# A change to a kernel

A Trainium2 kernel in raw Bass. Each change is traced through the code before it is run; then its result is given, and at the end why.

## The inputs

From the reference program:

~~~python
D_MODEL = 1024
BATCH = 1
SEQ = 128
DEPTH = 1
DEC_BATCH = 1
DEC_SEQ = 512
PAST_LEN = 128
GRID_W = 64
RMS_EPS = 1e-6
DN_HEADS = 8
DN_DK = 128
DN_DV = 128
DN_WK = DN_HEADS * DN_DK
DN_WV = DN_HEADS * DN_DV
DN_CONV = 3
DN_CHUNK = 64
NA_HEADS = 8
NA_HD = 64
NA_W = NA_HEADS * NA_HD
NA_KR = 8
NA_KC = 16
NA_QCB = 16
NA_SLAB = 32
NA_NCB = GRID_W // NA_QCB
FFN_HIDDEN = -(-8 * D_MODEL // (3 * 256)) * 256
OFF_Z = 2 * DN_WK + DN_WV
OFF_BETA = OFF_Z + DN_WV
OFF_A = OFF_BETA + 2 * DN_HEADS
OFF_NA = OFF_A + 2 * DN_HEADS
OFF_GATE = OFF_NA + 3 * NA_W
N_IN = OFF_GATE + 2 * D_MODEL
kernel_name = 'hybrid_deltanet_natten_dit_step'
_drawn_inputs = setup_inputs
def setup_inputs(seed: int = 0) -> dict:
    key = jax.random.key(seed)
    ks = jax.random.split(key, 26)
    f32 = jnp.float32
    D = D_MODEL
    def nrm(k, shape, s):
        return jax.random.normal(k, shape, f32) * s
    dt = jnp.exp(jax.random.uniform(ks[13], (DEPTH, 2, DN_HEADS), f32, math.log(1e-3), math.log(1e-1)))
    return {
        'x_prompt': nrm(ks[0], (BATCH, SEQ, D), 1.0),
        'x_sample': nrm(ks[1], (DEC_BATCH, DEC_SEQ, D), 1.0),
        'c': nrm(ks[2], (DEC_BATCH, D), 1.0),
        'cache_na_k': nrm(ks[3], (DEC_BATCH, DEPTH, PAST_LEN, NA_HEADS, NA_HD), 1.0),
        'cache_na_v': nrm(ks[4], (DEC_BATCH, DEPTH, PAST_LEN, NA_HEADS, NA_HD), 1.0),
        'state_dn': nrm(ks[5], (DEC_BATCH, DEPTH, 2, DN_HEADS, DN_DK, DN_DV), DN_DK ** -0.5),
        'c_ctx': nrm(ks[6], (D,), 1.0),
        'w_ada': nrm(ks[7], (DEPTH, D, 6 * D), 0.5 * D ** -0.5),
        'b_ada': nrm(ks[8], (DEPTH, 6 * D), 0.02),
        'norm1_g': 1.0 + nrm(ks[9], (DEPTH, D), 0.02),
        'w_in': nrm(ks[10], (DEPTH, D, N_IN), D ** -0.5),
        'dn_conv': nrm(ks[11], (DEPTH, DN_CONV, 2 * DN_WK + DN_WV), DN_CONV ** -0.5),
        'dn_a_log': jnp.log(jax.random.uniform(ks[12], (DEPTH, 2, DN_HEADS), f32, 1.0, 16.0)),
        'dn_dt_bias': dt + jnp.log(-jnp.expm1(-dt)),
        'dn_norm_g': 1.0 + nrm(ks[14], (DEPTH, DN_DV), 0.02),
        'w_pa': nrm(ks[15], (DEPTH, DN_WV, D), DN_WV ** -0.5),
        'na_qnorm_g': 1.0 + nrm(ks[16], (DEPTH, NA_HD), 0.02),
        'na_knorm_g': 1.0 + nrm(ks[17], (DEPTH, NA_HD), 0.02),
        'na_rpb': nrm(ks[18], (DEPTH, NA_HEADS, 2 * NA_KR - 1, 2 * NA_KC - 1), 0.1),
        'w_pb': nrm(ks[19], (DEPTH, NA_W, D), NA_W ** -0.5),
        'w_out': nrm(ks[20], (DEPTH, D, D), D ** -0.5),
        'norm2_g': 1.0 + nrm(ks[21], (DEPTH, D), 0.02),
        'ffn_w1': nrm(ks[22], (DEPTH, D, FFN_HIDDEN), D ** -0.5),
        'ffn_w3': nrm(ks[23], (DEPTH, D, FFN_HIDDEN), D ** -0.5),
        'ffn_w2': nrm(ks[24], (DEPTH, FFN_HIDDEN, D), FFN_HIDDEN ** -0.5),
    }
def setup_inputs(seed=0):
    import zlib
    import numpy as np
    out = dict(_drawn_inputs(seed))
    spreads = {}
    factors = {'cache_na_k': 5.32,
     'cache_na_v': 3.913,
     'state_dn': 6.653,
     'dn_norm_g': 26.873,
     'na_qnorm_g': 8.0,
     'na_knorm_g': 8.21,
     'na_rpb': 64.0,
     'norm2_g': 8.0}
    for name, (base, spread) in spreads.items():
        noise = np.random.default_rng([zlib.crc32(name.encode()), seed]).standard_normal(out[name].shape)
        drawn = base * np.exp(spread * noise) if base else spread * noise
        out[name] = jnp.asarray(drawn.astype(out[name].dtype))
    for name, factor in factors.items():
        out[name] = (out[name] * factor).astype(out[name].dtype)
    return out
~~~

## The kernel

This version passes the check below. Parts that the changes do not touch are left out, as marked.

~~~python
from contextlib import ExitStack
import numpy as np
import concourse.bass as bass
from concourse import mybir
F32 = mybir.dt.float32
ACT = mybir.ActivationFunctionType
ALU = mybir.AluOpType
AX = mybir.AxisListType
ds = bass.ds
P = 128
D = 1024
KD = D // P
CTX, LAT = 128, 512
TOK = LAT + CTX
NT = TOK // P
CT = LAT // P
EPS = 1e-6
H, DK = 8, 128
U = 2 * NT
OFF_Z = 3 * D
OFF_BETA = OFF_Z + D
OFF_NA = OFF_BETA + 4 * H
NA_H, NA_D = 8, 64
NA_W = NA_H * NA_D
OFF_GATE = OFF_NA + 3 * NA_W
FFN = 2816
KF = FFN // P
KP = NA_W // P
GRID_W, ROWS = 64, 8
KR, KC = 8, 16
# ... lines 31 to 55 left out
class Steps:
    def __init__(self, sem, names):
        self.sem, self.names, self.at = sem, names, {n: i + 1 for i, n in enumerate(names)}
        assert len(self.at) == len(names), names
        self.n, self.next = len(names), 0
    def done(self, ins, name):
        assert self.names[self.next % self.n] == name, (self.names[self.next % self.n], name)
        self.next += 1
        ins.then_inc(self.sem, 1)
    def value(self, turn, name):
        return (turn + 1) * self.n + self.at[name]
def wait_apart(e, passed, *waits):
    values = [value if isinstance(value, int) else e.to_reg(value) for _, value in waits]
    e.wait_ge(passed, 1)
    for (sem, _), value in zip(waits, values):
        e.wait_ge(sem, value)
# ... lines 72 to 82 left out
def act_steps():
    names = ["decay", "silu q", "silu k", "silu v", "square", "norm", "kq", "k rows", "L diag", "L pairs", "P5", "Y5", "P6", "Y6"]
    for s in range(NT):
        if s:
            names += [f"qs {s} {d}" for d in "fb"]
# ... lines 88 to 93 stand in the diff
    for n in (1, 2, 3, 4):
        names += [f"P{n}", f"X{n}", f"XT{n}"]
# ... lines 96 to 102 left out
UNITS = [(hh, c) for hh in range(2) for c in range(NT)]
NU = len(UNITS)
# ... lines 105 to 126 left out
def build(nc, A):
    top = ExitStack()
    with top:
        def sb(name, shape, stack=top):
            return stack.enter_context(nc.sbuf_tensor(name, shape, F32))
        def sem(name):
            return top.enter_context(nc.semaphore(name))
# ... lines 134 to 141 left out
        xT = sb("xT", [P, KD, TOK])
        hT = sb("hT", [P, KD, TOK])
        oT = sb("oT", [P, H, TOK])
# ... lines 145 to 150 stand in the diff
        w_in = A["w_in"][0].rearrange("(k p) n -> p k n", p=P)
        w_ada = A["w_ada"][0].rearrange("(k p) n -> p k n", p=P)
# ... lines 153 to 157 left out
        vec_out = sem("vec_out")
# ... lines 159 to 179 left out
        strip = {k: sem(f"strip_{k}") for k in "qkvz"}
# ... lines 181 to 186 stand in the diff
        pe_dn = Steps(sem("pe_dn"), pe_steps())
# ... lines 188 to 200 stand in the diff
        nss_done = sem("nss_done")
# ... lines 202 to 207 left out
        pe_na = Steps(sem("pe_na"), pe_na_steps())
        act_na = Steps(sem("act_na"), act_na_steps())
# ... lines 210 to 219 stand in the diff
        sq2_done = sem("sq2_done")
# ... lines 221 to 227 left out
        pe_f1 = Steps(sem("pe_f1"), ["a0", "b0", "a1", "b1"])
        act_f1 = Steps(sem("act_f1"), ["a0", "a1"])
        dve_f1 = Steps(sem("dve_f1"), ["h0", "h1"])
        ld_f2 = [sem(f"ld_f2{i}") for i in range(2)]
        pe_f2 = Steps(sem("pe_f2"), ["m0", "m1", "turn 0", "turn 1"])
        dve_f2 = Steps(sem("dve_f2"), ["x0", "x1"])
        act_f2 = Steps(sem("act_f2"), ["y0", "y1"])
# ... lines 235 to 239 left out
        WA = sb("WA", [P, 4, KD, P], work)
        start = work.enter_context(ExitStack())
        xin = sb("xin", [P, NT, D], start)
        rows = sb("rows", [P, 2, P], start)
# ... lines 244 to 292 left out
        orm = sb("orm", [P, NT], dn)
# ... lines 294 to 300 stand in the diff
        nrms = sb("nrms", [P, 2, NT, NA_H], na)
        nrn = sb("nrn", [P, 2, NT, NA_H], na)
        ngain = sb("ngain", [P, 2, NA_D], na)
        ck = sb("ck", [P, NA_W], na)
        cv = sb("cv", [P, NA_W], na)
        win = sb("win", [P, CT, 3 * KC], na)
        bias = sb("bias", [P, 2, ROWS, 3 * KC], na)
# ... lines 308 to 321 left out
        na.close()
        work.close()
        late = top.enter_context(ExitStack())
        act = sb("act", [P, KF, TOK], late)
# ... lines 326 to 331 stand in the diff
        dg2 = sb("dg2", [P, NT, P], late)
        xo = sb("xo", [P, 2, TOK], late)
# ... lines 334 to 336 left out
        SEG = ((0, LAT), (LAT, CTX))
        def wide(w):
            return w[:, :, :, :].rearrange("p s k c -> p (s k c)").rearrange("p (k c) -> p k c", k=KD)
# ... lines 340 to 342 left out
        def _(e):
            e.dma_start(sq_c[:, :, :], A["squares"].rearrange("p (a b) -> p a b", a=6)).then_inc(ld_const, 16)
            e.dma_start(lv_c[:, :, :], A["levels"].rearrange("p (a b) -> p a b", b=32)).then_inc(ld_const, 16)
            e.dma_start(rows[0:48, 0, :], A["b_ada"][0].rearrange("(r c) -> r c", c=P)).then_inc(ld_vec, 16)
            e.dma_start(rows[48:56, 0, :], A["norm1_g"][0].rearrange("(r c) -> r c", c=P)).then_inc(ld_vec, 16)
            e.dma_start(rows[56:64, 0, :], A["norm2_g"][0].rearrange("(r c) -> r c", c=P)).then_inc(ld_vec, 16)
            e.dma_start(rows[64:65, 0, :], A["dn_norm_g"]).then_inc(ld_vec, 16)
            e.dma_start(rows[65:73, 0, :], A["c"][0].rearrange("(r c) -> r c", c=P)).then_inc(ld_vec, 16)
            e.dma_start(rows[73:81, 0, :], A["c_ctx"].rearrange("(r c) -> r c", c=P)).then_inc(ld_vec, 16)
            e.dma_start(rows[0:72, 1, :], A["dn_conv"][0].rearrange("t (r c) -> (t r) c", c=P)).then_inc(ld_vec, 16)
            for t in range(NT):
                src = A["x_sample"][0, t * P:(t + 1) * P, :] if t < CT else A["x_prompt"][0]
# ... lines 355 to 360 left out
            with e.Fori(1, 4) as i:
                for s in range(4):
                    if s % 2 == 0:
                        e.wait_ge(ada_mm, i * 2 + (s // 2 - 1))
                    e.dma_start(WA[:, s, :, :], w_ada[:, :, ds((i * 4 + s) * P, P)]).then_inc(ld_wa[s], 16)
            for kind in "qkv":
                off = "qkv".index(kind) * D
                e.dma_start(W[:, slot[kind], :, :], w_in[:, :, off:off + P]).then_inc(ld_w[kind], 16)
            def head(h, more):
                for d in range(2):
                    e.wait_ge(pe_dn.sem, pe_dn.value(h - 1, f"ks {NT - 1} b"))
                    e.wait_ge(dve_dn.sem, dve_dn.value(h - 1, f"S {NT - 2} b"))
                    e.dma_start(S[:, d, :], A["state_dn"][0, 0, d, ds(h, 1), :, :].rearrange("o k v -> k (o v)")).then_inc(ld_S, 16)
                e.wait_ge(strip["z"], h + 1)
                e.dma_start(W[:, slot["z"], :, :], w_in[:, :, ds(OFF_Z + h * P, P)]).then_inc(ld_w["z"], 16)
                if more:
                    for kind in "qkv":
                        off = "qkv".index(kind) * D
                        e.wait_ge(strip[kind], h + 1)
                        e.dma_start(W[:, slot[kind], :, :], w_in[:, :, ds(off + (h + 1) * P, P)]).then_inc(ld_w[kind], 16)
# ... lines 381 to 399 stand in the diff
            e.dma_start(rpb_dram[0:1, 32:32 + NA_H * RPB], A["na_rpb"][0].rearrange("h a b -> (h a b)").unsqueeze(0)).then_inc(rpb_pad, 16)
            e.wait_ge(rpb_pad, 48)
            shifted = rpb_dram[0:1, 31:32]
            shifted = bass.AP(shifted.tensor, shifted.offset, [[2 * KC - 1, NA_H * (2 * KR - 1)], [-1, KC], [1, 3 * KC]])
            e.dma_start(rpb_rows_dram[:, :].rearrange("c (r x) -> r c x", x=3 * KC), shifted).then_inc(rpb_rows, 16)
            e.wait_ge(dve_dn.sem, dve_dn.value(H - 1, "o out"))
# ... lines 406 to 419 stand in the diff
                    e.dma_start(bias[r * KC:(r + 1) * KC, hh, :, :], src.rearrange("c (r x) -> c r x", r=ROWS)).then_inc(ld_bias[hh], 16)
            for hh in range(2):
                bias_in(0, hh)
            e.wait_ge(proj_out, 3 * NT)
# ... lines 424 to 433 stand in the diff
            def pair(p, more):
                following = e.snap(p + 1) if more else None
                e.wait_ge(dve_na.sem, dve_na.value(p, "k rows"))
                e.dma_start(A["new_k"][0, 0].rearrange("t h d -> t (h d)")[:, ds(p * P, P)], krow_n[:, CT, :]).then_inc(st_k, 16)
                if more:
                    for hh in range(2):
                        e.wait_ge(pool_na.sem, pool_na.value(p, f"bias {hh}"))
                        bias_in(following, hh)
            with e.Fori(0, KP - 1) as p:
                pair(p, True)
# ... lines 444 to 456 stand in the diff
                e.dma_start(W[:, i, :, :], wo[:, :, (4 + i) * P:(5 + i) * P]).then_inc(ld_o[i], 16)
            f1 = [A[w][0].rearrange("(k p) n -> p k n", p=P) for w in ("ffn_w1", "ffn_w3")]
            f2 = A["ffn_w2"][0].rearrange("(k p) n -> p k n", p=P)
            def ffn_in(f, i):
                e.dma_start(W[:, i, :, :], f1[i % 2][:, :, ds((2 * f + i // 2) * P, P)]).then_inc(ld_f[i], 16)
# ... lines 462 to 486 left out
        def _(e):
# ... lines 488 to 532 left out
            def strip_mm(kind, k, h1):
                if k == 0:
                    e.wait_ge(ld_w[kind], h1 * 16)
                for b, (a, n) in enumerate(SEG):
                    m = e.matmul(ps[:, b, 0:n], W[:, slot[kind], k, :], hT[:, k, a:a + n], start=k == 0, stop=k == KD - 1, skip_group_check=True)
                if k == KD - 1:
                    m.then_inc(strip[kind], 1)
            e.wait_ge(vec_out, 1)
            for kind, before in (("q", None), ("k", "q"), ("v", "k")):
                if before:
# ... lines 543 to 563 stand in the diff
                for d in range(2):
                    e.matmul(ps[:, 2 + d, :], sq_c[:, (GT, LT)[d], :], gm[:, d * NT:d * NT + CT, :], start=True, stop=True)
# ... lines 566 to 572 stand in the diff
                wait(act_dn, "square")
                for w in range(2):
                    for t in range(NT):
                        m = e.matmul(ps[:, 7, 256 + w * NT + t:257 + w * NT + t], sqkq[:, t, w, :], sq_c[:, ONE, 0:1], start=True, stop=True, skip_group_check=True)
# ... lines 577 to 581 left out
                wait(act_dn, "silu v")
                for w in range(2):
                    for t in range(NT):
                        at = 1 + t * P + (t == CT)
                        src = kq[:, t, 0, :] if w == 0 else conv[:, 2, at:at + P]
# ... lines 587 to 607 stand in the diff
                    else:
                        wait(act_dn, "P5")
# ... lines 610 to 630 stand in the diff
                wait(pool_dn, "A")
# ... lines 632 to 660 left out
                filler(zfill, 99)
                wait(act_dn, f"v {NT - 1} f")
                for s in (0, 2):
                    for n in (s, s + 1):
# ... lines 665 to 672 stand in the diff
                wait(dve_dn, "o normed")
                for t in range(NT):
                    dst = ps[:, 2, t * P:(t + 1) * P] if t < CT else ps[:, 3, 0:P]
                    m = e.transpose(dst, osum[:, t, :], IDN)
                pe_dn.done(m, "turn o")
            with e.Fori(0, H - 1) as h:
                head(h, True)
# ... lines 680 to 695 stand in the diff
            def pair(p):
                def wait(steps, name, turn=p):
                    e.wait_ge(steps.sem, steps.value(turn, name))
                def score(i):
# ... lines 700 to 702 left out
                    if i >= 2:
                        wait(dve_na, f"max {i - 2}")
# ... lines 705 to 710 left out
                wait(dve_na, "k rows")
                wait(act_na, "T lat", p - 1)
                wait(dve_na, "T ctx", p - 1)
                wait(act_na, "out", p - 1)
# ... lines 715 to 725 left out
                for i, (hh, c) in enumerate(UNITS):
# ... lines 727 to 736 left out
                    wait(act_na, f"PT {i}")
# ... lines 738 to 744 left out
            def product(bank, w, k_n, x, wait_k=None):
                for k in range(k_n):
                    if wait_k:
                        e.wait_ge(wait_k, k + 1)
                    for b, (a, n) in enumerate(SEG):
                        m = e.matmul(ps[:, bank + b, 0:n], w[:, k, :], x[:, k, a:a + n], start=k == 0, stop=k == k_n - 1, skip_group_check=True)
# ... lines 751 to 765 stand in the diff
                    e.wait_ge(ld_o[i], j * 16 + 16)
                    e.wait_ge(dve_wo.sem, dve_wo.value(j - 1, f"x{i}"))
                    pe_wo.done(product(2 * i, W[:, i, :, :], KD, yT), f"o{i}")
# ... lines 769 to 777 left out
            e.sem_inc(pe_f1.sem, 4)
# ... lines 779 to 802 left out
        def _(e):
# ... lines 804 to 834 left out
            e.activation(sp[:, 1, :, :], sp[:, 2, :, :], ACT.Ln, bias=1.0).then_inc(ba_act, 1)
# ... lines 836 to 841 left out
            for n in range(6):
                kind, d = (EG, EG, EK, EK, GL, GL)[n], n % 2
                src = ps[:, 2, n * 40:(n + 1) * 40].rearrange("p (t h) -> p t h", h=H)
                m = e.activation(pu[:, :, kind, d, :].rearrange("p h t -> p t h"), src, ACT.Exp)
            m.then_inc(prm_done, 1)
            def raw_out(kind, h1):
                j = "qkv".index(kind)
# ... lines 849 to 857 stand in the diff
                    e.wait_ge(steps.sem, steps.value(turn, name))
# ... lines 859 to 894 left out
                for q in (2, 3):
                    m = e.activation(LNTd[q * 32:q * 32 + 32, :, q * 32:q * 32 + 32], LNT[q * 32:q * 32 + 32, :, q * 32:q * 32 + 32], ACT.Copy)
                act_dn.done(m, "L diag")
                for p, c, u in ((0, 32, 0), (64, 96, 0), (32, 0, NT), (96, 64, NT)):
# ... lines 899 to 915 stand in the diff
                        for d in range(2):
# ... lines 917 to 934 left out
                e.wait_ge(strip["z"], h + 2)
# ... lines 936 to 938 left out
                wait(pe_dn, "ada rows")
                wait(pe_dn, "ada", h - 1)
# ... lines 941 to 946 left out
                act_dn.done(e.activation(orm[:, :], oss[:, :], ACT.Sqrt, bias=epsc[:, 0:1], scale=1.0 / DK), "o norm")
# ... lines 948 to 953 stand in the diff
            e.wait_ge(dve_dn.sem, dve_dn.value(H - 1, "o out"))
            e.wait_ge(pe_dn.sem, pe_dn.value(H - 1, "turn o"))
            e.wait_ge(pool_dn.sem, pool_dn.value(H - 1, "A"))
            for j in range(3):
                for t in range(NT):
                    n = j * NT + t
                    e.wait_ge(proj_mm, n + 1)
                    e.activation(qkv[:, j, t, :], ps[:, n % 4, :], ACT.Copy).then_inc(proj_out, 1)
# ... lines 962 to 966 left out
                if j < 2:
                    e.wait_ge(nss_done, NT * (j + 1))
                    e.activation(nrms[:, j, :, :], nss[:, j, :, :], ACT.Sqrt, bias=epsc[:, 0:1], scale=1.0 / NA_D).then_inc(nrms_done, 1)
            e.wait_ge(ld_nc, 80)
            e.wait_ge(proj_out, 3 * NT)
            e.sem_inc(act_na.sem, act_na.n)
            def pair(p):
                def wait(steps, name, turn=p):
                    e.wait_ge(steps.sem, steps.value(turn, name))
# ... lines 976 to 981 left out
                for i in range(NU + 1):
                    if i < NU:
                        _, _, (lo, hi) = key_tiles(UNITS[i][1])
                        wait(dve_na, f"-max {i}")
# ... lines 986 to 993 left out
                wait(pe_na, f"PV {NU - 1}")
# ... lines 995 to 999 left out
            e.wait_ge(act_na.sem, act_na.value(KP - 1, "out"))
            e.wait_ge(dve_na.sem, dve_na.value(KP - 1, f"P {NU - 1}"))
            e.wait_ge(st_v, 16)
# ... lines 1003 to 1015 stand in the diff
            e.wait_ge(ss2_mm, 1)
            e.activation(ss2[:, :], ps[:, 0, 0:NT], ACT.Sqrt, bias=epsc[:, 0:1], scale=1.0 / D).then_inc(rms2_done, 1)
# ... lines 1018 to 1022 left out
            e.sem_inc(act_f1.sem, 2)
# ... lines 1024 to 1029 left out
            e.sem_inc(act_f2.sem, 2)
# ... lines 1031 to 1041 left out
        def _(e):
# ... lines 1043 to 1092 left out
            def head(h, more):
                def wait(steps, name, turn=h):
                    e.wait_ge(steps.sem, steps.value(turn, name))
                def done(m, name):
                    dve_dn.done(m, name)
# ... lines 1098 to 1210 left out
                wait(act_dn, "silu z")
                oh = oT[:, ds(h, 1), :].rearrange("p o c -> p (o c)")
                e.scalar_tensor_tensor(oT[:, ds(h, 1), 0:LAT].rearrange("p o c -> p (o c)"), ps[:, 2, :], cols[:, DNG:DNG + 1], zs[:, 0:LAT], ALU.mult, ALU.mult)
                done(e.scalar_tensor_tensor(oT[:, ds(h, 1), LAT:TOK].rearrange("p o c -> p (o c)"), ps[:, 3, 0:CTX], cols[:, DNG:DNG + 1], zs[:, LAT:TOK], ALU.mult, ALU.mult), "o out")
# ... lines 1215 to 1224 stand in the diff
                    e.wait_ge(nsq_done, n + 1)
                    e.tensor_reduce(nss[:, j, t, :], nsq[:, n % 2, :].rearrange("p (h d) -> p h d", d=NA_D), AX.X, ALU.add).then_inc(nss_done, 1)
# ... lines 1227 to 1234 left out
            e.tensor_scalar(ngain[:, 0, :], ngain[:, 0, :], float(NA_D) ** -0.5, None, ALU.mult).then_inc(ngain_done, 1)
            e.wait_ge(ngain_done, 1)
            e.wait_ge(nrow_done, 2)
            e.sem_inc(dve_na.sem, dve_na.n)
            e.sem_inc(st_k, 16)
            def pair(p):
                def wait(steps, name, turn=p):
                    e.wait_ge(steps.sem, steps.value(turn, name))
                wait(pe_na, "turn", p - 1)
                for j, rows_ in enumerate((qrow, krow_n)):
# ... lines 1245 to 1248 left out
                    src = qkv[:, j, :, ds(p * P, P)].rearrange("p t (h d) -> p t h d", d=NA_D)
# ... lines 1250 to 1254 left out
                for i in range(NU + 1):
                    if i < NU:
                        hh, c = UNITS[i]
                        _, _, (lo, hi) = key_tiles(c)
                        wait_apart(e, ngain_done, (pe_na.sem, pe_na.value(p, f"score {i}")), (pool_na.sem, pool_na.value(p, f"bias {hh}")))
                        add = bm[:, hh, c if c < CT else 0, lo:hi]
                        m = e.tensor_tensor_reduce(Sx[:, i % 2, lo:hi], ps[:, i % 2, lo:hi], add, 1.0, -3.0e38, ALU.add, ALU.max, mx[:, i:i + 1])
                        dve_na.done(m, f"max {i}")
                        wait(dve_na, f"max {i}")
                        dve_na.done(e.tensor_scalar(nmx[:, i:i + 1], mx[:, i:i + 1], -1.0, None, ALU.mult), f"-max {i}")
                    if i:
                        _, _, (lo, hi) = key_tiles(UNITS[i - 1][1])
                        wait(act_na, f"exp {i - 1}")
                        dve_na.done(e.reciprocal(rs[:, i - 1:i], sm[:, i - 1:i]), f"1/sum {i - 1}")
                        wait(dve_na, f"1/sum {i - 1}")
# ... lines 1270 to 1273 left out
            e.tensor_tensor(mods[:, 16:48, :], mods[:, 16:48, :], cols[:, B_ADA + 16:B_ADA + 48].unsqueeze(2).to_broadcast([P, 32, 2]), ALU.add).then_inc(mods_done, 1)
            e.wait_ge(mods_done, 1)
            e.scalar_tensor_tensor(gain2[:, :, :], mods[:, 32:40, :], 1.0, cols[:, N2:N2 + 8].unsqueeze(2).to_broadcast([P, KD, 2]), ALU.add, ALU.mult).then_inc(mods_done, 1)
# ... lines 1277 to 1291 stand in the diff
                    e.wait_ge(pe_wo.sem, pe_wo.value(j, f"o{i}"))
                    for b, (a, n) in enumerate(SEG):
                        x = xT[:, ds(j * 4 + i, 1), a:a + n].rearrange("p o c -> p (o c)")
                        gate = mods[:, ds(j * 4 + i + 16, 1), b]
# ... lines 1296 to 1300 left out
            e.tensor_tensor(dg2[:, :, :], IDN.unsqueeze(1).to_broadcast([P, NT, P]), rn2[:, :].unsqueeze(2).to_broadcast([P, NT, P]), ALU.mult).then_inc(dg2_done, 1)
            e.wait_ge(rstd2_mm, 1)
            e.wait_ge(dve_wo.sem, dve_wo.value(1, "x3"))
            for k in range(KD):
                e.tensor_tensor(hT[:, k, 0:LAT], xT[:, k, 0:LAT], ps[:, 6, :], ALU.mult)
                e.tensor_tensor(hT[:, k, LAT:TOK], xT[:, k, LAT:TOK], ps[:, 7, 0:CTX], ALU.mult).then_inc(xn2_done, 1)
            e.sem_inc(dve_f1.sem, 2)
# ... lines 1308 to 1316 left out
            with e.Fori(0, KD // 2) as n:
                for i in range(2):
                    e.wait_ge(pe_f2.sem, pe_f2.value(n, f"m{i}"))
                    e.wait_ge(pe_f2.sem, pe_f2.value(n - 1, f"turn {i}"))
                    for b, (a, w) in enumerate(SEG):
                        x = xT[:, ds(2 * n + i, 1), a:a + w].rearrange("p o c -> p (o c)")
                        gate = mods[:, ds(2 * n + i + 40, 1), b]
# ... lines 1324 to 1333 left out
                def wait(steps, name, turn=h):
                    e.wait_ge(steps.sem, steps.value(turn, name))
# ... lines 1336 to 1354 left out
            e.wait_ge(act_dn.sem, act_dn.value(H - 1, "ada"))
# ... lines 1356 to 1382 left out
def kernel(**inputs):
# ... lines 1384 to 1388 left out
    A = {n: nc.dram_tensor("in_" + n, a.shape, mybir.dt.from_np(a.dtype), kind="ExternalInput").ap() for n, a in arrays.items()}
    for name, shape in _OUTS:
        A[name] = nc.dram_tensor("out_" + name, shape, F32, kind="ExternalOutput").ap()
# ... lines 1392 to 1394 left out
~~~

## The check

Each version is built for the chip and then run in the instruction-level simulator with its race detector on. The run must end, and the outputs must be finite and agree with the reference within bounds. A version can fail by a data race, a semaphore race, a deadlock, NaN or inf, wrong values, a read of memory that it has not written, or a refusal by the build. The simulator fills memory that was never written with NaN and refuses most reads of bytes that still belong to an earlier tile.

## Change 1, to the kernel above

~~~diff
--- before.py
+++ after.py
@@ -88,6 +88,8 @@
         names += [f"v {s} {d}" for d in "fb"]
         names += [f"state {d}" for d in "fb"] if not s else []
     return names + ["silu z", "ada rows", "o square", "o norm", "ada"]
+NE = 4
+assert NE * (H - 1) * P == 3 * NA_W + 2 * D
 def dve_steps():
     names = ["prm", "taps", "conv q", "conv k", "conv v", "1/norm", "beta", "-beta", "v rows", "kv ctx", "L", "L diag"]
     names += ["P0", "X0", "XT0"]
@@ -145,6 +147,8 @@
         naT = sb("naT", [P, KP, TOK])
         W = sb("W", [P, 4, KD, P])
         ps = top.enter_context(nc.psum_tensor("ps", [P, 8, 512], F32))
+        WE = naT[:, 2:4, :].rearrange("p a c -> p (a c)")[:, 0:D].rearrange("p (k c) -> p k c", k=KD)
+        stage = naT[:, 0:2, :]
         IDN = sq_c[:, ID, :]
         ONES = sq_c[:, ONE, :]
         B_ADA, N1, N2, DNG, CONV = 0, 48, 56, 64, 65
@@ -181,6 +185,11 @@
         raw = {k: sem(f"raw_{k}") for k in "qkv"}
         conv_part = sem("conv_part")
         bk_part = sem("bk_part")
+        ld_e = sem("ld_e")
+        strip_e = sem("strip_e")
+        e_out = sem("e_out")
+        st_e = [sem(f"st_e{i}") for i in range(2)]
+        ext_dram = nc.dram_tensor("ext_dram", (NE * (H - 1), P, TOK), F32)
         ld_S = sem("ld_S")
         st_S = sem("st_S")
         slot = {"q": 0, "k": 1, "v": 2, "z": 3}
@@ -188,13 +197,12 @@
         act_dn = Steps(sem("act_dn"), act_steps())
         dve_dn = Steps(sem("dve_dn"), dve_steps())
         pool_dn = Steps(sem("pool_dn"), POOL_STEPS)
-        ld_nw = [sem(f"ld_nw{j}") for j in range(3)]
+        ld_fq = [sem(f"ld_fq{j}") for j in range(3)]
         ld_nc = sem("ld_nc")
         rpb_pad = sem("rpb_pad")
         rpb_rows = sem("rpb_rows")
         ld_bias = [sem(f"ld_bias{hh}") for hh in range(2)]
         zrow_done = sem("zrow_done")
-        hg_done = sem("hg_done")
         proj_mm = sem("proj_mm")
         proj_out = sem("proj_out")
         nsq_done = sem("nsq_done")
@@ -210,10 +218,11 @@
         dve_na = Steps(sem("dve_na"), dve_na_steps())
         pool_na = Steps(sem("pool_na"), ["bias 0", "bias 1"])
         ld_m = [sem(f"ld_m{i}") for i in range(4)]
+        ld_g = [sem(f"ld_g{i}") for i in range(2)]
         mods_done = sem("mods_done")
-        pe_mg = Steps(sem("pe_mg"), ["gA", "gB", "pA", "pB"])
-        act_mg = Steps(sem("act_mg"), ["gA", "gB"])
-        dve_mg = Steps(sem("dve_mg"), ["yA", "yB", "y"])
+        pe_mg = Steps(sem("pe_mg"), ["pA0", "pB0", "pA1", "pB1"])
+        act_mg = Steps(sem("act_mg"), ["g0", "g1"])
+        dve_mg = Steps(sem("dve_mg"), ["yA0", "yB0", "y0", "yA1", "yB1", "y1"])
         ld_o = [sem(f"ld_o{i}") for i in range(4)]
         pe_wo = Steps(sem("pe_wo"), [f"o{i}" for i in range(4)])
         dve_wo = Steps(sem("dve_wo"), [f"x{i}" for i in range(4)])
@@ -294,7 +303,9 @@
         orn = sb("orn", [P, NT], dn)
         dn.close()
         na = work.enter_context(ExitStack())
-        hG = sb("hG", [P, KD, CT, P], na)
+        fq = WA[:, :, :, :].rearrange("p s k c -> p (s k c)")[:, 0:KP * TOK].rearrange("p (s c) -> p s c", s=KP)
+        fk = W[:, :, :, :].rearrange("p s k c -> p (s k c)")[:, 0:KP * TOK].rearrange("p (s c) -> p s c", s=KP)
+        fv = sb("fv", [P, KP, TOK], na)
         qkv = sb("qkv", [P, 3, NT, NA_W], na)
         nsq = sb("nsq", [P, 2, NA_W], na)
         nss = sb("nss", [P, 2, NT, NA_H], na)
@@ -326,6 +337,9 @@
         yT = act[:, 0:KD, :]
         sg = sb("sg", [P, 2, TOK], late)
         pr = sb("pr", [P, 2, TOK], late)
+        gates = act[:, KD:KD + 4, :].rearrange("p (i g) c -> p i g c", i=2)
+        sgm = act[:, KD + 4:KD + 8, :].rearrange("p (i g) c -> p i g c", i=2)
+        prod = act[:, KD + 8:KD + 12, :].rearrange("p (i g) c -> p i g c", i=2)
         W2 = sb("W2", [P, 2, KF, P], late)
         ss2 = sb("ss2", [P, NT], late)
         rn2 = sb("rn2", [P, NT], late)
@@ -381,19 +395,32 @@
                 for s in range(4):
                     e.wait_ge(pe_dn.sem, pe_dn.value(h - 1, "ada rows"))
                     e.dma_start(WA[:, s, :, :], w_ada[:, :, ds((16 + h * 4 + s) * P, P)]).then_inc(ld_wa[s], 16)
+                def extra_in(j):
+                    e.wait_ge(strip_e, h * NE + (j + 1))
+                    e.dma_start(WE, w_in[:, :, ds(OFF_NA + (h * NE + j) * P, P)]).then_inc(ld_e, 16)
+                def extra_store(j):
+                    e.wait_ge(e_out, h * NE + (j + 2))
+                    e.dma_start(ext_dram[ds(h * NE + j, 1), :, :].rearrange("o p c -> p (o c)"), stage[:, j % 2, :]).then_inc(st_e[j % 2], 16)
+                if more:
+                    extra_in(0)
+                    for j in (1, 2, 3):
+                        extra_in(j)
+                        extra_store(j - 1)
                 for d in range(2):
                     e.wait_ge(act_dn.sem, act_dn.value(h, f"state {'fb'[d]}"))
                     e.dma_start(A["new_state"][0, 0, d, ds(h, 1), :, :].rearrange("o k v -> k (o v)"), Sc[:, d, :]).then_inc(st_S, 16)
+                if more:
+                    extra_store(3)
             e.wait_ge(ada_mm, 9)
             with e.Fori(0, H - 1) as h:
                 head(h, True)
             head(H - 1, False)
+            for i in range(2):
+                e.wait_ge(st_e[i], 16 * NE // 2 * (H - 1) + 16)
+            e.dma_start(fk, ext_dram[KP:2 * KP, :, :].rearrange("s p c -> p s c")).then_inc(ld_fq[1], 16)
+            e.wait_ge(pe_dn.sem, pe_dn.value(H - 1, "ada rows"))
+            e.dma_start(fq, ext_dram[0:KP, :, :].rearrange("s p c -> p s c")).then_inc(ld_fq[0], 16)
             e.wait_ge(st_S, 16 * 2 * H + 32)
-            na_w = w_in[:, :, OFF_NA:OFF_NA + 3 * NA_W]
-            e.wait_ge(pe_dn.sem, pe_dn.value(H - 1, "ada rows"))
-            e.dma_start(wide(WA), na_w[:, :, 0:NA_W]).then_inc(ld_nw[0], 16)
-            e.wait_ge(strip["z"], H + 1)
-            e.dma_start(wide(W), na_w[:, :, NA_W:2 * NA_W]).then_inc(ld_nw[1], 16)
             e.wait_ge(zrow_done, 1)
             e.dma_start(rpb_dram[0:1, 0:32], zrow[:, :]).then_inc(rpb_pad, 16)
             e.dma_start(rpb_dram[0:1, 32 + NA_H * RPB:], zrow[:, :]).then_inc(rpb_pad, 16)
@@ -406,14 +433,13 @@
             e.wait_ge(act_dn.sem, act_dn.value(H - 1, "ada"))
             e.wait_ge(pe_dn.sem, pe_dn.value(H - 1, "turn o"))
             e.wait_ge(pool_dn.sem, pool_dn.value(H - 1, "A"))
+            e.dma_start(fv[:, :, :], ext_dram[2 * KP:3 * KP, :, :].rearrange("s p c -> p s c")).then_inc(ld_fq[2], 16)
             e.dma_start(ck[:, :], A["cache_na_k"][0, 0].rearrange("t h d -> t (h d)")).then_inc(ld_nc, 16)
             e.dma_start(cv[:, :], A["cache_na_v"][0, 0].rearrange("t h d -> t (h d)")).then_inc(ld_nc, 16)
             e.dma_start(win[:, :, :], A["window"].rearrange("p (c x) -> p c x", c=CT)).then_inc(ld_nc, 16)
             e.dma_start(ngain[:, 0, :], A["na_qnorm_g"].partition_broadcast(P).rearrange("p o d -> p (o d)")).then_inc(ld_nc, 16)
             e.dma_start(ngain[:, 1, :], A["na_knorm_g"].partition_broadcast(P).rearrange("p o d -> p (o d)")).then_inc(ld_nc, 16)
             e.wait_ge(rpb_rows, 16)
-            e.wait_ge(proj_mm, NT)
-            e.dma_start(wide(WA), na_w[:, :, 2 * NA_W:3 * NA_W]).then_inc(ld_nw[2], 16)
             def bias_in(p, hh):
                 for r in range(ROWS):
                     src = rpb_rows_dram[:, ds(((2 * p + hh) * (2 * KR - 1) + KR - 1 - r) * 3 * KC, ROWS * 3 * KC)]
@@ -424,10 +450,10 @@
             e.dma_start(A["new_v"][0, 0].rearrange("t h d -> t (h d)"), qkv[:, 2, CT, :]).then_inc(st_v, 16)
             pa_w = A["w_pa"][0].rearrange("(k p) n -> p k n", p=P)
             pb_w = A["w_pb"][0].rearrange("(k p) n -> p k n", p=P)
-            merge_w = ((w_in, OFF_GATE, KD), (w_in, OFF_GATE + D, KD), (pa_w, 0, KD), (pb_w, 0, KP))
-            def merge_in(n, i):
-                w, off, k = merge_w[i]
-                e.dma_start(W[:, i, 0:k, :], w[:, :, ds(off + n * P, P)]).then_inc(ld_m[i], 16)
+            merge_w = ((pa_w, KD), (pb_w, KP)) * 2
+            def merge_in(f, i):
+                w, k = merge_w[i]
+                e.dma_start(W[:, i, 0:k, :], w[:, :, ds((2 * f + i // 2) * P, P)]).then_inc(ld_m[i], 16)
             e.wait_ge(proj_mm, 2 * NT)
             for i in range(4):
                 merge_in(0, i)
@@ -444,13 +470,25 @@
             pair(KP - 1, False)
             e.wait_ge(st_k, 16 * KP + 16)
             e.wait_ge(st_v, 16)
-            with e.Fori(1, KD) as n:
-                for i, name in enumerate(pe_mg.names):
-                    wait_apart(e, zrow_done, (pe_mg.sem, pe_mg.value(n - 1, name)))
-                    merge_in(n, i)
+            def gates_in(f, i):
+                for g in range(2):
+                    src = ext_dram[ds(3 * KP + g * KD + 2 * f + i, 1), :, :].rearrange("o p c -> p (o c)")
+                    e.dma_start(gates[:, i, g, :], src).then_inc(ld_g[i], 16)
+            e.wait_ge(act_na.sem, act_na.value(KP - 1, "out"))
+            e.wait_ge(dve_na.sem, dve_na.value(KP - 1, f"P {NU - 1}"))
+            e.wait_ge(pool_na.sem, pool_na.value(KP - 1, "bias 1"))
+            for i in range(2):
+                gates_in(0, i)
+            with e.Fori(1, KD // 2) as f:
+                for i in range(2):
+                    for n in (2 * i, 2 * i + 1):
+                        wait_apart(e, zrow_done, (pe_mg.sem, pe_mg.value(f - 1, pe_mg.names[n])))
+                        merge_in(f, n)
+                    wait_apart(e, zrow_done, (act_mg.sem, act_mg.value(f - 1, f"g{i}")))
+                    gates_in(f, i)
             wo = A["w_out"][0].rearrange("(k p) n -> p k n", p=P)
             for i, name in enumerate(pe_mg.names):
-                e.wait_ge(pe_mg.sem, pe_mg.value(KD - 1, name))
+                e.wait_ge(pe_mg.sem, pe_mg.value(KD // 2 - 1, name))
                 e.dma_start(W[:, i, :, :], wo[:, :, i * P:(i + 1) * P]).then_inc(ld_o[i], 16)
             for i in range(4):
                 e.wait_ge(pe_wo.sem, pe_wo.value(0, f"o{i}"))
@@ -543,21 +581,36 @@
                     e.wait_ge(raw[before], 1)
                 for k in range(KD):
                     strip_mm(kind, k, 1)
+            e.sem_inc(strip_e, 1)
             e.sem_inc(pe_dn.sem, pe_dn.n)
             def head(h, more):
                 def wait(steps, name, turn=h):
                     e.wait_ge(steps.sem, steps.value(turn, name))
-                fill = [("k", k) for k in range(KD)] + [("v", k) for k in range(KD)] if more else []
+                fill = [(kind, k) for kind in ("k", 1, "v", 2) for k in range(KD)] if more else []
                 zfill = [("z", k) for k in range(KD)]
                 def filler(queue, n=1):
                     for _ in range(min(n, len(queue))):
                         kind, k = queue.pop(0)
                         if k == 0:
                             if kind == "z" and not more:
-                                wait(act_dn, "silu z", h - 1)
+                                e.wait_ge(e_out, h * NE + 1)
+                            elif kind == "v":
+                                e.wait_ge(e_out, h * NE + 3)
+                            elif kind in ("k", "z"):
+                                e.wait_ge(e_out, h * NE + (2 if kind == "k" else 4))
                             else:
-                                e.wait_ge(raw[{"k": "q", "v": "k", "z": "v"}[kind]], h + 2)
-                        strip_mm(kind, k, h + 1 if kind == "z" else h + 2)
+                                e.wait_ge(raw[{1: "k", 2: "v"}[kind]], h + 2)
+                        if kind in (1, 2):
+                            extra_mm(kind, k)
+                        else:
+                            strip_mm(kind, k, h + 1 if kind == "z" else h + 2)
+                def extra_mm(j, k):
+                    if k == 0:
+                        e.wait_ge(ld_e, h * (16 * NE) + 16 * (j + 1))
+                    for b, (a, n) in enumerate(SEG):
+                        m = e.matmul(ps[:, b, 0:n], WE[:, k, :], hT[:, k, a:a + n], start=k == 0, stop=k == KD - 1, skip_group_check=True)
+                    if k == KD - 1:
+                        m.then_inc(strip_e, 1)
                 wait(pool_dn, "g mask")
                 wait(dve_dn, "o out", h - 1)
                 wait(act_dn, "ada", h - 1)
@@ -566,7 +619,7 @@
                     m = e.matmul(ps[:, 4, d * P:(d + 1) * P], sq_c[:, (GT, LT)[d], :], gm[:, d * NT + CT, :], start=True, stop=True, skip_group_check=True)
                 pe_dn.done(m, "dt")
                 if more:
-                    wait(act_dn, "silu z", h - 1)
+                    e.wait_ge(e_out, h * NE + 1)
                     e.wait_ge(raw["v"], h + 1)
                     for k in range(KD):
                         strip_mm("q", k, h + 2)
@@ -587,21 +640,24 @@
                         dst = ps[:, 2 + w, t * P:(t + 1) * P] if t < CT else ps[:, 4, w * P:(w + 1) * P]
                         m = e.transpose(dst, src, IDN)
                 pe_dn.done(m, "turn k v")
-                filler(fill, 3)
+                if more:
+                    e.wait_ge(raw["q"], h + 2)
+                    for k in range(KD):
+                        extra_mm(0, k)
                 wait(act_dn, "L diag")
                 wait(dve_dn, "L diag")
                 for u in range(U):
                     m = e.matmul(ps[:, 5, u * 32:(u + 1) * 32], LNTd[:, u, :], lv_c[:, 2 * len(LEVELS), :], start=True, stop=True, skip_group_check=True)
                 pe_dn.done(m, "P0")
                 for n in range(1, 6):
-                    filler(fill)
+                    filler(fill, (3, 2, 3)[(2 * n - 2) % 3])
                     wait(dve_dn, f"X{n - 1}")
                     if n == 5:
                         wait(act_dn, "L pairs")
                     for u in range(U):
                         m = e.matmul(ps[:, 5, u * 32:(u + 1) * 32], (LNTd if n < 5 else LNTp)[:, u, :], Xc[:, u, :], start=True, stop=True, skip_group_check=True)
                     pe_dn.done(m, f"P{n}")
-                    filler(fill)
+                    filler(fill, (3, 2, 3)[(2 * n - 1) % 3])
                     wait(dve_dn, f"XT{n - 1}")
                     if n < 5:
                         wait(dve_dn, f"P{n}")
@@ -610,21 +666,20 @@
                     for u in range(U):
                         m = e.matmul(ps[:, 6, u * 32:(u + 1) * 32], XTd[:, u, :], Pc[:, u, :], start=True, stop=True, skip_group_check=True)
                     pe_dn.done(m, f"Y{n}")
-                filler(fill)
+                filler(fill, 2)
                 wait_apart(e, vec_out, (act_dn.sem, act_dn.value(h, "Y5")), (dve_dn.sem, dve_dn.value(h, "Y5")))
                 for u in range(U):
                     lo, hi, d = (0, 64, 0) if u < NT else (64, 0, 1)
                     c = (u % NT) * 64
                     m = e.matmul(ps[hi:hi + 64, 5 + d, c:c + 64], LNT[lo:lo + 64, u, hi:hi + 64], X64[lo:lo + 64, u, :], start=True, stop=True, skip_group_check=True)
                 pe_dn.done(m, "P6")
-                filler(fill)
+                filler(fill, 3)
                 wait_apart(e, vec_out, (act_dn.sem, act_dn.value(h, "P6")), (dve_dn.sem, dve_dn.value(h, "P6")))
                 for u in range(U):
                     lo, hi, d = (0, 64, 0) if u < NT else (64, 0, 1)
                     c = (u % NT) * 64
                     m = e.matmul(ps[lo:lo + 64, 2 + d, c:c + 64], P6c[hi:hi + 64, u, :], XT[hi:hi + 64, u, hi:hi + 64], start=True, stop=True, skip_group_check=True)
                 pe_dn.done(m, "Y6")
-                filler(fill, 99)
                 wait(act_dn, "Y6")
                 wait(dve_dn, "Y6")
                 wait(pool_dn, "kd")
@@ -665,8 +720,11 @@
                         e.wait_ge(ld_wa[n], h * 16 + 80)
                     m = ada_rows(ps[0:2, 4, s * P:(s + 2) * P], s)
                 pe_dn.done(m, "ada rows")
-                wait(act_dn, "ada rows")
-                wait(dve_dn, f"o {NT - 1} b")
+                if more:
+                    wait(act_dn, "silu z")
+                    for k in range(KD):
+                        extra_mm(3, k)
+                wait_apart(e, vec_out, (act_dn.sem, act_dn.value(h, "ada rows")), (dve_dn.sem, dve_dn.value(h, f"o {NT - 1} b")))
                 for s in range(4):
                     m = e.transpose(ps[:, 7, 272 + 2 * s:274 + 2 * s], arow[0:2, s * P:(s + 1) * P], sq_c[0:2, ID, 0:2])
                 pe_dn.done(m, "ada")
@@ -680,16 +738,14 @@
             head(H - 1, False)
             e.wait_ge(act_dn.sem, act_dn.value(H - 1, "ada"))
             e.wait_ge(dve_dn.sem, dve_dn.value(H - 1, "o out"))
-            e.wait_ge(hg_done, 1)
             for j in range(3):
-                e.wait_ge(ld_nw[j], 16)
+                e.wait_ge(ld_fq[j], 16)
                 for t in range(NT):
                     n = j * NT + t
                     if n >= 4:
                         e.wait_ge(proj_out, n - 3)
-                    for k in range(KD):
-                        tokens = hG[:, k, t, :] if t < CT else hT[:, k, LAT:TOK]
-                        m = e.matmul(ps[:, n % 4, :], tokens, wide((WA, W, WA)[j])[:, k, :], start=k == 0, stop=k == KD - 1)
+                    for s in range(KP):
+                        m = e.transpose(ps[:, n % 4, s * P:(s + 1) * P], (fq, fk, fv)[j][:, s, t * P:(t + 1) * P], IDN)
                     m.then_inc(proj_mm, 1)
             e.wait_ge(proj_out, 3 * NT)
             e.sem_inc(pe_na.sem, pe_na.n)
@@ -751,15 +807,13 @@
                 return m
             e.wait_ge(act_na.sem, act_na.value(KP - 1, "out"))
             e.sem_inc(pe_mg.sem, pe_mg.n)
-            with e.Fori(0, KD) as n:
-                for i, (name, x, k_n) in enumerate((("gA", hT, KD), ("gB", hT, KD), ("pA", oT, KD), ("pB", naT, KP))):
-                    e.wait_ge(ld_m[i], n * 16 + 16)
-                    if i < 2:
-                        e.wait_ge(act_mg.sem, act_mg.value(n - 1, name))
-                    else:
-                        e.wait_ge(dve_mg.sem, dve_mg.value(n - 1, ("yA", "yB")[i - 2]))
+            with e.Fori(0, KD // 2) as f:
+                for i, name in enumerate(pe_mg.names):
+                    e.wait_ge(ld_m[i], f * 16 + 16)
+                    e.wait_ge(dve_mg.sem, dve_mg.value(f - 1, "y" + name[1:]))
+                    x, k_n = ((oT, KD), (naT, KP))[i % 2]
                     pe_mg.done(product(2 * i, W[:, i, :, :], k_n, x), name)
-            e.wait_ge(dve_mg.sem, dve_mg.value(KD - 1, "y"))
+            e.wait_ge(dve_mg.sem, dve_mg.value(KD // 2 - 1, "y1"))
             e.sem_inc(pe_wo.sem, 4)
             with e.Fori(0, 2) as j:
                 for i in range(4):
@@ -849,9 +903,18 @@
                 e.wait_ge(strip[kind], h1)
                 e.activation(raws[:, j, 1:1 + LAT], ps[:, 0, :], ACT.Copy)
                 e.activation(raws[:, j, 2 + LAT:2 + TOK], ps[:, 1, 0:CTX], ACT.Copy).then_inc(raw[kind], 1)
+            def extra_out(j, h):
+                e.wait_ge(strip_e, h * NE + (j + 2))
+                e.wait_ge(st_e[j % 2], h * (16 * NE // 2) + 16 * (j // 2) + 16)
+                blocks = ps[:, 0, :].rearrange("p (r b c) -> p b r c", r=ROWS, c=KC)
+                e.activation(stage[:, j % 2, 0:LAT].rearrange("p (b r c) -> p b r c", b=CT, c=KC), blocks, ACT.Copy)
+                e.activation(stage[:, j % 2, LAT:TOK], ps[:, 1, 0:CTX], ACT.Copy).then_inc(e_out, 1)
             e.wait_ge(zero_done, 2)
             for kind in "qkv":
                 raw_out(kind, 1)
+            for i in range(2):
+                e.sem_inc(st_e[i], 16)
+            e.sem_inc(e_out, 1)
             e.sem_inc(act_dn.sem, act_dn.n)
             def head(h, more):
                 def wait(steps, name, turn=h):
@@ -899,17 +962,20 @@
                     m = e.activation(LNTp[p:p + 32, u:u + NT, c:c + 32], LNT[p:p + 32, u:u + NT, c:c + 32], ACT.Copy)
                 act_dn.done(m, "L pairs")
                 if more:
+                    extra_out(0, h)
                     raw_out("k", h + 2)
+                    extra_out(1, h)
+                    raw_out("v", h + 2)
                 wait(pe_dn, "P5")
                 act_dn.done(e.activation(Pc[:, :, :], ps[:, 5, 0:U * 32].rearrange("p (u c) -> p u c", u=U), ACT.Copy), "P5")
                 wait(pe_dn, "Y5")
                 act_dn.done(e.activation(Yc[:, :, :], ps[:, 6, 0:U * 32].rearrange("p (u c) -> p u c", u=U), ACT.Copy), "Y5")
                 wait(pe_dn, "P6")
                 act_dn.done(e.activation(P6c[64:128, 0:NT, :], ps[64:128, 5, 0:NT * 64].rearrange("p (u c) -> p u c", u=NT), ACT.Copy), "P6")
+                if more:
+                    extra_out(2, h)
                 wait(pe_dn, "Y6")
                 act_dn.done(e.activation(XT[0:64, 0:NT, 64:128], ps[0:64, 2, 0:NT * 64].rearrange("p (u c) -> p u c", u=NT), ACT.Copy), "Y6")
-                if more:
-                    raw_out("v", h + 2)
                 for s in range(NT):
                     tile = ((CT, CT), (0, 3), (1, 2), (2, 1), (3, 0))[s]
                     if s:
@@ -948,6 +1014,8 @@
                 wait(pe_dn, "ada")
                 m = e.activation(mods[:, ds(16 + h * 4, 4), :], ps[:, 7, 272:280].rearrange("p (s c) -> p s c", s=4), ACT.Copy)
                 act_dn.done(m, "ada")
+                if more:
+                    extra_out(3, h)
             with e.Fori(0, H - 1) as h:
                 head(h, True)
             head(H - 1, False)
@@ -1003,13 +1071,15 @@
             e.wait_ge(st_k, 16 * KP + 16)
             e.wait_ge(pool_na.sem, pool_na.value(KP - 1, "bias 1"))
             e.sem_inc(act_mg.sem, 2)
-            with e.Fori(0, KD) as n:
-                for i, name in enumerate(("gA", "gB")):
-                    e.wait_ge(pe_mg.sem, pe_mg.value(n, name))
-                    e.wait_ge(dve_mg.sem, dve_mg.value(n - 1, ("yA", "yB")[i]))
-                    e.activation(sg[:, i, 0:LAT], ps[:, 2 * i, :], ACT.Sigmoid)
-                    act_mg.done(e.activation(sg[:, i, LAT:TOK], ps[:, 2 * i + 1, 0:CTX], ACT.Sigmoid), name)
-            e.wait_ge(pe_mg.sem, pe_mg.value(KD - 1, "gB"))
+            with e.Fori(0, KD // 2) as f:
+                for i in range(2):
+                    e.wait_ge(ld_g[i], f * 32 + 32)
+                    e.wait_ge(dve_mg.sem, dve_mg.value(f - 1, f"yB{i}"))
+                    for g in range(2):
+                        blocks = gates[:, i, g, 0:LAT].rearrange("p (b r c) -> p r b c", b=CT, c=KC)
+                        e.activation(sgm[:, i, g, 0:LAT].rearrange("p (r b c) -> p r b c", b=CT, c=KC), blocks, ACT.Sigmoid)
+                    act_mg.done(e.activation(sgm[:, i, :, LAT:TOK], gates[:, i, :, LAT:TOK], ACT.Sigmoid), f"g{i}")
+            e.wait_ge(pe_mg.sem, pe_mg.value(KD // 2 - 1, "pB1"))
             for n in range(KD):
                 e.wait_ge(dve_wo.sem, dve_wo.value(n // 4, f"x{n % 4}"))
                 e.activation(hT[:, n, :], xT[:, n, :], ACT.Square).then_inc(sq2_done, 1)
@@ -1215,10 +1285,6 @@
             with e.Fori(0, H - 1) as h:
                 head(h, True)
             head(H - 1, False)
-            for k in range(KD):
-                blocks = hT[:, k, 0:LAT].rearrange("p (r b c) -> p b r c", r=ROWS, c=KC)
-                m = e.tensor_copy(hG[:, k, :, :].rearrange("p b (r c) -> p b r c", c=KC), blocks)
-            m.then_inc(hg_done, 1)
             for j in range(2):
                 for t in range(NT):
                     n = j * NT + t
@@ -1277,15 +1343,18 @@
             e.wait_ge(mods_done, 2)
             e.wait_ge(act_na.sem, act_na.value(KP - 1, "out"))
             e.sem_inc(dve_mg.sem, 3)
-            with e.Fori(0, KD) as n:
-                e.wait_ge(dve_mg.sem, dve_mg.value(n - 1, "y"))
-                for i, (name, gate, proj) in enumerate((("yA", "gA", "pA"), ("yB", "gB", "pB"))):
-                    e.wait_ge(act_mg.sem, act_mg.value(n, gate))
-                    e.wait_ge(pe_mg.sem, pe_mg.value(n, proj))
-                    e.tensor_tensor(pr[:, i, 0:LAT], sg[:, i, 0:LAT], ps[:, 4 + 2 * i, :], ALU.mult)
-                    dve_mg.done(e.tensor_tensor(pr[:, i, LAT:TOK], sg[:, i, LAT:TOK], ps[:, 5 + 2 * i, 0:CTX], ALU.mult), name)
-                e.wait_ge(dve_mg.sem, dve_mg.value(n, "yB"))
-                dve_mg.done(e.tensor_tensor(yT[:, ds(n, 1), :].rearrange("p o c -> p (o c)"), pr[:, 0, :], pr[:, 1, :], ALU.add), "y")
+            with e.Fori(0, KD // 2) as f:
+                for i in range(2):
+                    e.wait_ge(act_mg.sem, act_mg.value(f, f"g{i}"))
+                    e.wait_ge(dve_mg.sem, dve_mg.value(f - 1, f"y{i}"))
+                    for g, mixer in enumerate("AB"):
+                        e.wait_ge(pe_mg.sem, pe_mg.value(f, f"p{mixer}{i}"))
+                        for b, (a, n) in enumerate(SEG):
+                            m = e.tensor_tensor(prod[:, i, g, a:a + n], sgm[:, i, g, a:a + n], ps[:, 4 * i + 2 * g + b, 0:n], ALU.mult)
+                        dve_mg.done(m, f"y{mixer}{i}")
+                    e.wait_ge(dve_mg.sem, dve_mg.value(f, f"yB{i}"))
+                    y = yT[:, ds(2 * f + i, 1), :].rearrange("p o c -> p (o c)")
+                    dve_mg.done(e.tensor_tensor(y, prod[:, i, 0, :], prod[:, i, 1, :], ALU.add), f"y{i}")
             e.sem_inc(dve_wo.sem, 4)
             with e.Fori(0, 2) as j:
                 for i in range(4):
~~~

### Trace

1. Hunks in order.
- `NE = 4` and an assert: 4·7·128 = 3584 against 3·512 + 2048 = 3584.
- `WE` (1024 floats in naT rows 2:4) and `stage` (naT rows 0:2).
- Semaphores `ld_e`, `strip_e`, `e_out`, `st_e[2]`; DRAM `ext_dram` (28, 128, 640); `ld_fq` replaces `ld_nw`; `hg_done` goes.
- `ld_g[2]`; `pe_mg` has 4 new names, `act_mg` 2, `dve_mg` 6 (it had 3).
- hG goes; `fq` in WA, `fk` in W, new `fv`. `gates`, `sgm`, `prod` lie in act blocks 8–19.
- SP: extra loads and stores per head, then loads of fq/fk/fv; merge weights two column blocks per trip; gate loads.
- PE: extra strips in banks 0 and 1, new filler counts, transposes for q/k/v, merge over 4 trips with banks 0–7.
- ACT: `extra_out`, seeds for `st_e` and `e_out`, sigmoid from SBUF.
- DVE: the hG copy goes; the merge loop is rewritten.

2. Filler count. `fill` holds 32 entries: k, 1, v, 2, eight each. The ten calls in n = 1..5 pop 3,2,3,3,2,3,3,2,3,3 = 27. The calls around P6 pop 2 and 3, giving 32, so dropping `filler(fill, 99)` leaves nothing behind. The last head has an empty list.

3. Banks 0 and 1, in turn. `e_out` is seeded to 1, then rises once per `extra_out`. In head 0: strip q waits `e_out` ≥ 1; extra 0 waits `raw["q"]` ≥ 2; strip k waits 2; extra 1 waits raw k; strip v waits 3; extra 2 waits raw v; z waits 4; extra 3 waits "silu z". Head 1 starts at 1·4 + 1 = 5, which extra 3's drain of head 0 gives. Head 7's z waits 29 = 1 + 28. Every writer of the banks follows the drain before it.

4. Could this order form a cycle with ACT? ACT drains extra 0, k, extra 1 and v before its "P5" wait. Strip v is pop 24, and the first nine calls sum to 24, so v ends ahead of the P5 matmuls. Extra 2 ends with the `filler(fill, 3)` after P6, and ACT drains it after its P6 copy, before "Y6". PE then goes on to wait for ACT's P6, which precedes that drain. No cycle appears.

5. `WE` reuse. `strip_e` is seeded to 1. `extra_in(j)` waits h·4 + j + 1, met by the seed and the extras finished so far, so the DMA follows the last reader. PE waits `ld_e` at h·64 + 16(j+1), a full count with only one load outstanding.

6. `stage` reuse. `st_e[i]` is seeded to 16. In head 0, j = 2 waits 32, after store 0; in head 1, j = 0 waits 48, after store 2. A store waits `e_out` ≥ h·4 + j + 2, exactly its own drain. SP issues store 0 before it blocks in `extra_in(2)`, so extra 2's drain can be reached. The final SP wait is 16·2·7 + 16 = 240 = 16 + 14·16: every store has landed before `ext_dram` is read back. That matters because, by the Trainium skill's DMA page, being on one queue does not order a read after an earlier write.

7. Aliases. `fk` covers 2560 floats of W, which is slots 0, 1 and half of 2; slot z begins at 3072, so the last head's z weights are not touched. Slots q/k/v were last read in head 6, ahead of its extra 3, and the `st_e` waits cover that. `fq` follows "ada rows" of head 7. `fv` follows `dve_dn` "o out", `act_dn` "ada", `pe_dn` "turn o" and `pool_dn` "A". Merge weights enter W after `proj_mm` ≥ 2·NT, when PE has finished with fk.

8. Transposes. Four 128-column fp32 outputs fill one bank, `ps[:, n % 4, s * P:(s + 1) * P]`. Nothing accumulates across them, and `proj_out` ≥ n − 3 guards reuse. The token order in `stage` is (b r c), the layout hG had. The gates are turned back with "p b r c" to "p r b c" views of three free dims. The row index 3·KP + g·KD + 2f + i runs from 12 to 27.

9. `gates` aliases na buffers. SP waits `act_na` "out", `dve_na` "P 9" (NU is 10), `pool_na` "bias 1", and `st_k` and `st_v` before the first load. `ld_g[i]` gains 32 per trip, and ACT waits f·32 + 32, a full count. ACT's own start waits cover `sgm`; DVE reaches `prod` only after `g0`.

10. Seeds of the merge's step counters. `Steps.value` is `(turn + 1) * self.n + self.at[name]`, so turn 0 presumes a seed of n. `pe_mg` gets `e.sem_inc(pe_mg.sem, pe_mg.n)`, which is 4. `act_mg` gets 2 with two names. `dve_mg` now has n = 6, yet the DVE line, plain context in the diff, is still `e.sem_inc(dve_mg.sem, 3)`. Does the shortfall of 3 stall anything, or only release waits early?

11. DVE trip f = 0, i = 0, with `dve_mg` at 3. `act_mg.value(0, "g0")` = 2 + 1 = 3; ACT needs `dve_mg` ≥ `value(-1, "yB0")` = 2 for that, which holds. `dve_mg.value(-1, "y0")` = 3 holds. PE's pA0 needs `value(-1, "yA0")` = 1 and pB0 needs 2, so both proceed. DVE does yA0, giving 4, then yB0, giving 5. Next comes `e.wait_ge(dve_mg.sem, dve_mg.value(f, f"yB{i}"))` = 6 + 2 = 8. The semaphore stands at 5.

12. Who could supply the other 3? Each printed `dve_mg.done` is on DVE and adds 1; the next one, "y0", sits behind the wait itself. The only other printed increment is the seed. `done` asserts only name order, which holds here, so the builder's assertion does not object.

13. The others pile up behind it. pA1 waits `value(-1, "yA1")` = 4 and pB1 waits 5; both pass, then PE at f = 1 needs `value(0, "yA0")` = 7. ACT at f = 0, i = 1 needs yB1 = 5 and passes, then at f = 1 needs 8. The final `dve_mg.value(3, "y1")` = 30 is never reached. SP's f = 1 loads run, but f = 2 waits on PE's second trip. PE, ACT and DVE all hold on one semaphore that only DVE raises.

14. Does the early release do damage before the stall? pB1 at `dve_mg` ≥ 5 writes banks 6 and 7, which have no earlier reader in this phase beyond the NA pass, and that is behind `act_na` "out". pA0 and pB0 use banks 0–3 once. No racing pair turns up before the stop.

15. Weighing. The strip, staging, alias and layout changes all balance in their counts. The seed of 3 against n = 6 makes DVE wait for 8 on a semaphore that it alone raises and that stands at 5, on every schedule, in the first merge trip. The forecast is a hang there, with no earlier fault seen in the printed lines.

Verdict before the run: it deadlocks (chance of passing: 3 in 100).

### Result

The version deadlocked.

~~~text
DeadlockException: Deadlock detected!
simulate(): machine quiescent with 43 timeline(s) still parked — deadlock:
  core 0 I-2256: parked on SemWait { wait: SyncWait { sync_type: semaphore, id: 189, ant_name: Some("dve_mg"), wait_mode: sem_ge_reg, wait_value: None, wait_reg: Some("PE_tmp_2253") }, receive_overhead_ns: 29 }
  core 0 I-3495: parked on SemWait { wait: SyncWait { sync_type: semaphore, id: 189, ant_name: Some("dve_mg"), wait_mode: sem_ge_reg, wait_value: None, wait_reg: Some("Activation_tmp_3492") }, receive_overhead_ns: 8 }
[cut]
~~~

## Trying a fix

Steps 10 to 12 found it. The message parks I-2256 (PE_tmp_2253) and I-3495 (Activation_tmp_3492) on dve_mg; the rest is cut. The seed must be n, which is 6, not 3. The other changed counters, pe_mg and act_mg, are seeded with their own lengths, 4 and 2.

~~~diff
--- before.py
+++ after.py
@@ -1343,5 +1343,5 @@
             e.wait_ge(mods_done, 2)
             e.wait_ge(act_na.sem, act_na.value(KP - 1, "out"))
-            e.sem_inc(dve_mg.sem, 3)
+            e.sem_inc(dve_mg.sem, dve_mg.n)
             with e.Fori(0, KD // 2) as f:
                 for i in range(2):
~~~

Seeded with 6, `dve_mg` reaches 8 after yA0 and yB0, so the add runs and gives 9; four trips end at 30, the value PE waits for. Early passes become exact, so no bank or `prod` half is released too soon. The risk is a fault hidden after the stall: the gate loads over former attention buffers, or the step from the merge to the output product. The printed waits cover both, though left-out lines remain. Chance of passing: 88 in 100.

The patched version passed the check.

The run confirms that the seed was the fault that stopped this version, and that the simulator finds no second one behind it; the patched version was not run on a chip. The patch cures the fault: it restores the count that every wait on `dve_mg` presumes. It adds no order beyond the intended one and gives up no part of the change. The printed seeds of `pe_mg`, `act_mg` and `dve_wo` already equal their lengths.

## Why change 1 failed

`Steps.value` is `(turn + 1) * self.n + self.at[name]`, so the waits of turn 0 presume that the semaphore was seeded with n. The rule comes from the code. Before the change the counter had three names, so the literal in its seed line equalled n. By the printed code, a chip would hang too, since nothing else in it raises the semaphore; not run there.

The trace in hindsight. Steps 10 to 12 decided it, and they hold. Recounted: the filler calls sum to 27 + 2 + 3 = 32, the final `st_e` wait is 240, the last `dve_mg` wait is 30. Steps 9 and 14 partly rest on left-out lines, the readers of the na buffers and of banks 6 and 7. The pass of the patched version, which differs in one line, settles the doubts on staging, aliases and token order for the simulator only.

To carry over. When a change alters how many names a `Steps` counter has, check that its initial `sem_inc` equals the new n, and run the first turn's values up to the first wait on the counter's own steps.
